# A change to a kernel

A Trainium2 kernel in raw Bass. Each change is traced through the code before it is run; then its result is given, and at the end why.

## The inputs

From the reference program:

~~~python
D_MODEL = 1024
BATCH = 1
SEQ = 256
DEPTH = 2
D_MIX = D_MODEL
D_POOL = D_MIX // 2
POOL_WINDOWS = (2, 4, 8, 16)
N_POOL_GROUPS = len(POOL_WINDOWS)
POOL_GROUP_DIM = D_POOL // N_POOL_GROUPS
D_ATTN = D_MIX - D_POOL
NA_HEAD_DIM = 32
NA_HEADS = D_ATTN // NA_HEAD_DIM
D_IN = D_POOL + 3 * D_ATTN
GRID_W = 64
NA_KH_MAX = 8
NA_KW = 16
D_FF = 4 * D_MODEL
N_EXPERTS = 8
TOP_K = 2
D_FF_EXPERT = (7 * D_MODEL) // 2
MOE_BLOCK = 256
RMS_EPS = 1e-6
N_DENSE = (DEPTH + 1) // 2
N_MOE = DEPTH // 2
kernel_name = 'hybrid_pool_natten_moe_encoder'
_drawn_inputs = setup_inputs
def setup_inputs(seed: int = 0) -> dict:
    key = jax.random.key(seed)
    ks = jax.random.split(key, 17)
    f32 = jnp.float32
    def nrm(k, shape, scale):
        return jax.random.normal(k, shape, f32) * scale
    def gain(k, shape):
        return 1.0 + 0.05 * jax.random.normal(k, shape, f32)
    return {
        'x': nrm(ks[0], (BATCH, SEQ, D_MODEL), 1.0),
        'mix_norm_pre': gain(ks[1], (DEPTH, D_MODEL)),
        'mix_norm_post': gain(ks[2], (DEPTH, D_MODEL)),
        'ffn_norm_pre': gain(ks[3], (DEPTH, D_MODEL)),
        'ffn_norm_post': gain(ks[4], (DEPTH, D_MODEL)),
        'w_in': nrm(ks[5], (DEPTH, D_MODEL, D_IN), D_MODEL ** -0.5),
        'pool_w': nrm(ks[6], (DEPTH, N_POOL_GROUPS, POOL_GROUP_DIM, POOL_GROUP_DIM), POOL_GROUP_DIM ** -0.5),
        'pool_scale': gain(ks[7], (DEPTH, D_POOL)),
        'na_rpb': nrm(ks[8], (DEPTH, NA_HEADS, 2 * NA_KH_MAX - 1, 2 * NA_KW - 1), 0.1),
        'w_out': nrm(ks[9], (DEPTH, D_MIX, D_MODEL), D_MIX ** -0.5),
        'dense_w_gate': nrm(ks[10], (N_DENSE, D_MODEL, D_FF), D_MODEL ** -0.5),
        'dense_w_up': nrm(ks[11], (N_DENSE, D_MODEL, D_FF), D_MODEL ** -0.5),
        'dense_w_down': nrm(ks[12], (N_DENSE, D_FF, D_MODEL), D_FF ** -0.5),
        'moe_router': nrm(ks[13], (N_MOE, D_MODEL, N_EXPERTS), D_MODEL ** -0.5),
        'moe_w_gate': nrm(ks[14], (N_MOE, N_EXPERTS, D_MODEL, D_FF_EXPERT), D_MODEL ** -0.5),
        'moe_w_up': nrm(ks[15], (N_MOE, N_EXPERTS, D_MODEL, D_FF_EXPERT), D_MODEL ** -0.5),
        'moe_w_down': nrm(ks[16], (N_MOE, N_EXPERTS, D_FF_EXPERT, D_MODEL), D_FF_EXPERT ** -0.5),
    }
def setup_inputs(seed=0):
    import zlib
    import numpy as np
    out = dict(_drawn_inputs(seed))
    spreads = {}
    factors = {}
    for name, (base, spread) in spreads.items():
        noise = np.random.default_rng([zlib.crc32(name.encode()), seed]).standard_normal(out[name].shape)
        drawn = base * np.exp(spread * noise) if base else spread * noise
        out[name] = __import__('jax').numpy.asarray(drawn.astype(out[name].dtype))
    for name, factor in factors.items():
        out[name] = (out[name] * factor).astype(out[name].dtype)
    return out
~~~

## The kernel

This version passes the check below. Parts that the changes do not touch are left out, as marked.

~~~python
from contextlib import ExitStack
import concourse.bass as bass
from concourse import mybir
from concourse.alu_op_type import AluOpType as ALU
ACT = mybir.ActivationFunctionType
AX = mybir.AxisListType
F32 = mybir.dt.float32
F32R = mybir.dt.float32r
I32 = mybir.dt.int32
P = 128
D = 1024
DT = D // P
S = 256
NT = S // P
DEPTH = 2
C4 = 512
C2 = 256
HEADS = 16
HD = 32
ROWS, COLS = 4, 64
QC = 32
WIN = 40
WIN0 = 24
KWIN = 16
RPB_H, RPB_R = 15 * 31, 31
# ... lines 26 to 31 left out
NE = 8
CAP = 96
PAIR = 64
ITEM_CAP = (CAP, PAIR, CAP, CAP, PAIR, CAP, CAP, PAIR)
ITEM_RANK = (0, 5, 1, 2, 6, 3, 4, 7)
EXTRA = 5
# ... lines 38 to 40 left out
DJ = D // 4
FT = FH // P
Q = 32
TG = CAP // Q
# ... lines 45 to 66 left out
K_ID, K_TRI, K_ONE = 0, P, 2 * P
# ... lines 68 to 70 left out
K_LT = K_EDGE + 64
# ... lines 72 to 81 left out
def hybrid_encoder(nc, x, mix_pre, mix_post, ffn_pre, ffn_post, w_in, pool_w, pool_scale, rpb,
                   w_out, d_gate, d_up, d_down, router, e_gate, e_up, e_down, consts, out):
    with ExitStack() as ctx:
        def sem(name):
            return ctx.enter_context(nc.semaphore(name))
# ... lines 87 to 109 left out
        pt23 = sb("pt23", [P, 2, D])
        h = sb("h", [P, NT, D])
        hs = sb("hs", [P, NT, D])
# ... lines 113 to 115 left out
        gpost = sb("gpost", [P, D])
# ... lines 117 to 120 left out
        st = sb("st", [P, 64])
# ... lines 122 to 126 left out
        sums = sb("sums", [P, 2, 4])
# ... lines 128 to 135 left out
        pt01 = sb("pt01", [P, 2, D], over="hs")
        assert 4 * RW <= 4 * 2 * D
        rwords = (sb("rwords_a", [P, RW], over="pt23"),
# ... lines 139 to 144 left out
        lgT = sb("lgT", [P, S], over="poolw", skip=4 * (DT * CAP + TG * DJ))
# ... lines 146 to 151 left out
        facc = sb("facc", [P, NT, D], over="prob")
        hid = sb("hid", [P, 2, TG, FJ], over="hT_hi")
        e = hid[:, :, :, :].rearrange("p h s (t r) -> p h s t r", r=Q)
        hidp = sb("hidp", [P, 2, FT, Q], over="hT_hi", skip=4 * 2 * TG * FJ)
        xT = sb("xT", [P, TG, DT, Q], over="poolw")
        y = sb("y", [P, TG, DJ], over="poolw", skip=4 * DT * CAP)
        pickw = sb("pickw", [P, NT, TG * P], over="poolw", skip=4 * (DT * CAP + TG * DJ))
        pick = sb("pick", [P, NT, CAP], over="poolw", skip=4 * (DT * CAP + TG * DJ + NT * TG * P))
        spread = sb("spread", [P, NT, TG, P], over="gpre")
        units = [sb(f"unit{k}", [P, UNIT], over="bias", skip=4 * UNIT * k) for k in range(SLOTS)]
        ident = cst[:, K_ID:K_ID + P]
# ... lines 163 to 172 left out
        before = cst[:, K_LT:K_LT + 64].rearrange("p (e f) -> p e f", e=NE)
# ... lines 174 to 182 left out
        def pt(k):
            t = pt01 if k < 2 else pt23
# ... lines 185 to 195 left out
                else:
                    out_.append((columns_half(src, c), hi.rearrange("p (t n) -> p t n", t=DT),
                                 lo.rearrange("p (t n) -> p t n", t=DT)))
            return out_
        def rows_first(seq):
            j = seq % (MIX_LOADS + DENSE_LOADS)
            return 4 <= j < MIX_LOADS or (j >= MIX_LOADS and DENSE[j - MIX_LOADS][0] == "down")
        pa, pb, pc, pd = (ctx.enter_context(nc.psum_tensor(n, [P, 2 * C4], F32)) for n in ("pa", "pb", "pc", "pd"))
        half_landed = sem("half_landed")
        w_landed = [sem(f"w_landed{i}") for i in range(RING)]
        unit_landed = [sem(f"unit_landed{i}") for i in range(SLOTS)]
        unit_done = sem("unit_done")
        hi_ready = sem("hi_ready")
        split_ready = sem("split_ready")
        half_done = sem("half_done")
# ... lines 211 to 215 left out
        gpost_landed = sem("gpost_landed")
# ... lines 217 to 221 left out
        squares = sem("squares")
# ... lines 223 to 247 left out
        rms_post = sem("rms_post")
        tile0_done = sem("tile0_done")
        h_ready = sem("h_ready")
# ... lines 251 to 275 left out
        spread_tp = sem("spread_tp")
        spread_ready = sem("spread_ready")
# ... lines 278 to 281 left out
        comb_done = sem("comb_done")
        facc_done = sem("facc_done")
# ... lines 284 to 286 left out
        def load_rwords(eng, layer, quarter):
            n = 4 * layer + quarter
            first = layer * HEADS * RPB_H + 4 * quarter * RPB_H + 7 * RPB_R + RPB_R // 2 - 8
            if layer:
                eng.wait_ge(bias_part, 2 * (n - 1))
            for r in range(ROWS):
                src = bass.AP(rpb.tensor, first - RPB_R * r - (QC - 1), [[1, QC], [1, RW]])
                eng.dma_start(word_buffer(layer, quarter)[QC * r:QC * (r + 1), :], src).then_inc(
                    rwords_landed[layer][quarter], 16)
        def window_delta(eng, link, layer, g, bufs):
            w = 2 << g
            src, n = uT[:, g, :], S + 2 * POOL_PAD
            for k in range(g + 1):
                n -= 1 << k
                dst = bufs[k % 2]
                link(eng.tensor_tensor(dst[:, 0:n], src[:, 0:n], src[:, (1 << k):(1 << k) + n], ALU.add))
# ... lines 303 to 305 left out
            link(eng.tensor_scalar(mean, mean, 1.0 / w, None, ALU.mult))
            ends = bass.AP(src, mean.offset, [list(mean.ap[0]), [S - 8, 2], [1, 8]])
            link(eng.tensor_tensor(ends, ends, edge[:, g], ALU.mult))
            return eng.tensor_tensor(delta[:, g, :], mean, uT[:, g, POOL_PAD:POOL_PAD + S], ALU.subtract)
        MH = 2 * MOE0
        def quad(j):
            return slice(Q * j, Q * (j + 1))
        def bank(half, s):
            return (pa, pb, pc)[s][:, half * C4:half * C4 + FJ]
# ... lines 315 to 328 left out
            return (i - NE) * EXTRA_TURNS + (-(-(NE * UNITS - slot) // SLOTS) + u // EXTRA_SLOTS + 1)
        def ends(i):
            return i * 2 - 6
# ... lines 332 to 339 stand in the diff
            sp.dma_start(h[:, :, :], x[0].rearrange("(t p) n -> p t n", p=P)).then_inc(x_landed, 16)
            sp.dma_start(cst[:, :], consts).then_inc(cst_landed, 16)
            def load(seq, src, tiles):
# ... lines 343 to 369 left out
            def load_unit(i, expert, u):
                part, v = u // DT, u % DT
                if part == 2:
# ... lines 373 to 375 left out
                else:
                    src = (e_gate, e_up)[part][0, expert].rearrange("e (t p) n -> p (e t) n", p=P)[:, v, :]
# ... lines 378 to 392 left out
            sp.wait_ge(rms_post, 2 * 3)
# ... lines 394 to 404 left out
            extra = sp.value_load(plan[0:1, 7:8], min_val=0, max_val=EXTRA)
            with sp.Fori(0, EXTRA) as n:
                with sp.If(n < extra):
# ... lines 408 to 411 left out
            for t in range(NT):
                sp.wait_ge(h_ready, 2 * 3 + t + 1)
# ... lines 414 to 416 left out
        def _(pool):
            steps = [0]
            def link(ins):
                steps[0] += 1
                ins.then_inc(pool_step, 1)
                pool.wait_ge(pool_step, steps[0])
# ... lines 423 to 427 left out
            def load_gpost(n):
                src = (mix_post if n % 2 == 0 else ffn_post)[n // 2]
                if n:
                    pool.wait_ge(h_ready, 2 * n)
                pool.dma_start(gpost[:, :], src.partition_broadcast(P)).then_inc(gpost_landed, 16)
            def build_bias(layer):
                for quarter in range(4):
                    pool.wait_ge(rwords_landed[layer][quarter], 64)
                    for b in range(2):
# ... lines 437 to 440 left out
                        first = 8 * (quarter // 2) + quarter % 2
                        pool.tensor_tensor(biasv[:, first:first + 7:2, b], words, m, ALU.add).then_inc(bias_part, 1)
# ... lines 443 to 557 left out
            pool.memset(facc[:, :, :].rearrange("p t n -> p (t n)"), 0.0).then_inc(facc_done, 1)
            plan_items()
        @block.tensor
        def _(pe):
            mm = pe.matmul
# ... lines 563 to 569 left out
            def transposes(n):
                for t in range(NT):
                    pe.wait_ge(hs_ready, 2 * n + t + 1)
                    bank = (pc, pd)[t]
# ... lines 574 to 579 left out
            def mixing(layer):
# ... lines 581 to 615 left out
                def turn(g):
# ... lines 617 to 662 left out
                if layer == 0:
                    pe.wait_ge(rows_landed, 16)
                    pe.transpose(pb[:, 0:8], rows[:, :], ident[0:8, 0:8]).then_inc(cols_tp, 1)
# ... lines 666 to 689 left out
                for g in range(4):
                    ins = mm(pc[:, g * S:(g + 1) * S], poolw[:, g, :], delta[:, g, :], start=True, stop=True)
# ... lines 692 to 696 left out
            def dense():
                h0 = 2 * MIX_LOADS
                for j, (what, b) in enumerate(DENSE):
                    for c in range(2):
                        parts = split_half(h0 + 2 * j + c)
                        if what == "down":
                            parts = [w.rearrange("p (t n) -> p t n", t=2) for w in parts]
                            pe.wait_ge(dhid_ready, 2 * b + c + 1)
                            for t in range(NT):
                                for f in range(2):
                                    still = [a[:, 2 * c + f, t * P:(t + 1) * P] for a in (dhid_hi, dhid_lo)]
                                    for n in range(2):
                                        ins = product((pa, pb)[t][:, n * C4:(n + 1) * C4], still,
# ... lines 710 to 714 left out
                        else:
# ... lines 716 to 718 left out
                            bank = (pc if what == "gate" else pd)[:, c * C4:(c + 1) * C4]
                            for f in range(2):
                                for dt in range(DT):
                                    if (j, c, f, dt) == (0, 0, 0, 4):
                                        pe.wait_ge(hT_ready, 4 * 2)
                                    ins = product(bank[:, f * S:(f + 1) * S], [w[:, dt, f * P:(f + 1) * P] for w in parts],
                                                  (hT_hi[:, dt, :], hT_lo[:, dt, :]), dt == 0, dt == DT - 1)
                        ins.then_inc(half_done, 1)
            def routing():
                pe.wait_ge(router_landed, 16)
                pe.wait_ge(hT_hi_ready, 4 * 3 + 2)
                for half in range(2):
                    if half:
                        pe.wait_ge(hT_ready, 4 * 3 + 2)
                    for j in range(4):
                        dt = 4 * half + j
                        ins = mm(pb[quad(j), 0:S], router_sb[:, dt, :], hT_full[:, dt, :], start=half == 0, stop=half == 1)
                ins.then_inc(logits_done, 1)
                pe.wait_ge(lgT_ready, 1)
                for t in range(NT):
                    ins = mm(pa[:, t * NE:(t + 1) * NE], lgT[:, t * P:(t + 1) * P], quad_sum, start=True, stop=True)
# ... lines 740 to 742 left out
                mm(pa[:, C4:C4 + 1], tri, sel0[:, 0:1], start=True, stop=True)
                mm(pa[:, C4 + 1:C4 + 2], ones, sel0[:, 0:1], start=True, stop=False)
                mm(pa[:, C4 + 1:C4 + 2], tri, sel0[:, 1:2], start=False, stop=True).then_inc(count0_done, 1)
# ... lines 746 to 748 left out
                mm(pb[:, C4:C4 + NE], tri, sel[:, 0], start=True, stop=True)
                mm(pb[:, C4 + NE:C4 + 2 * NE], ones, sel[:, 0], start=True, stop=False)
                mm(pb[:, C4 + NE:C4 + 2 * NE], tri, sel[:, 1], start=False, stop=True)
                mm(pb[:, C4 + 2 * NE:C4 + 3 * NE], ones, sel[:, 0], start=True, stop=False)
                mm(pb[:, C4 + 2 * NE:C4 + 3 * NE], ones, sel[:, 1], start=False, stop=True).then_inc(count_done, 1)
            def gather(i, groups):
                pe.wait_ge(pick_ready, i + 1)
                for s in range(groups):
                    for t in range(NT):
                        for j in range(4):
                            blocks = hs[:, t, :].rearrange("p (b j a) -> p b j a", j=4, a=Q)[:, :, j, :]
# ... lines 760 to 789 stand in the diff
                def landed(u):
                    pe.wait_ge(unit_landed[unit_slot(i, u)], unit_loads(i, u) * 16)
                def project_tokens(dt, u, half, s):
                    w = units[unit_slot(i, u)]
                    for j in range(4):
                        at = half * FH + j * FJ
                        ins = mm(bank(half, s)[quad(j)], xT[:, s, dt, :], w[:, at:at + FJ],
                                 start=dt == 0, stop=dt == DT - 1)
                    return ins
                def project_hidden(half, u, tiles, s):
                    for t in tiles:
                        for j in range(4):
                            at = t * D + j * DJ
                            w = units[unit_slot(i, u + at // UNIT)][:, at % UNIT:at % UNIT + DJ]
                            ins = mm(down_out[s][quad(j)], e[:, half, s, t, :], w, start=half == t == 0 and s != 2,
                                     stop=half == 1 and t == FT - 1, skip_group_check=s == 2)
                    return ins
                if not first:
                    pe.wait_ge(facc_done, ends(i) if extra else i)
                if extra:
                    gather(i, groups)
                pe.wait_ge(x_ready, i + 1)
                for dt in range(DT):
                    landed(dt)
                    for half in range(2):
                        for s in range(groups):
                            if first and dt == 0 and (half, s) == (1, 1):
                                pe.wait_ge(slots_ready, 1)
                            ins = project_tokens(dt, dt, half, s)
# ... lines 819 to 824 stand in the diff
                    for half in range(2):
                        for s in range(groups):
                            if dt == 0:
# ... lines 828 to 832 left out
                if not first:
                    pe.wait_ge(y_act, i)
                for v in range(0, DT, 2):
# ... lines 836 to 838 left out
                    landed(u)
                    for s in range(groups):
                        if v % HALF_UNITS == 0:
# ... lines 842 to 850 stand in the diff
                    ins.then_inc(unit_done, 1)
                    if v == HALF_UNITS and not (last or extra):
                        pe.wait_ge(spread_ready, i + 1)
                        gather(i + 1, after)
# ... lines 855 to 857 left out
                if last or extra:
# ... lines 859 to 868 left out
            for i in range(NE):
                g = [ITEM_CAP[n] // Q for n in (max(i - 1, 0), i)] + [ITEM_CAP[i + 1] // Q if i + 1 < NE else TG]
                expert_item(i, g[1], g[0], g[2], first=i == 0, last=i == NE - 1)
            extra = pe.value_load(plan[0:1, 7:8], min_val=0, max_val=EXTRA)
            with pe.Fori(0, EXTRA) as n:
                with pe.If(n < extra):
                    expert_item(n + NE, TG, TG, TG, extra=True)
        @block.scalar
        def _(act):
            counts = {"split": 0, "squares": 0}
            def split_to(n):
                while counts["split"] < n:
# ... lines 881 to 884 left out
                    elif c == 0 or k == 1:
# ... lines 886 to 889 left out
                    act.activation(hi, src, ACT.Copy).then_inc(hi_ready, 1)
                    counts["split"] += 1
            def rms(dst, src, c):
                counts["squares"] += 1
                s = st[:, c:c + 1]
                act.activation(dst, src, ACT.Square, accum_out=s).then_inc(squares, 1)
                act.wait_ge(squares, counts["squares"])
                return act.activation(s, s, ACT.Sqrt, scale=1.0 / D, bias=cst[:, K_EPS:K_EPS + 1])
            def pre_norm(n):
                for t in range(NT):
                    if n == 0:
                        act.wait_ge(x_landed, 16)
                    else:
                        act.wait_ge(h_ready, 2 * (n - 1) + t + 1)
                    rms(hs[:, t, :], h[:, t, :], 2 * n + t).then_inc(rms_pre, 1)
                for t in range(NT):
                    if n == 3:
                        act.wait_ge(hs_tp, 4 * n + 2 * t + 1)
                        act.activation(hT_full[:, 0:4, t * P:(t + 1) * P],
                                       (pc, pd)[t][:, 0:C4].rearrange("p (a n) -> p a n", a=4),
                                       ACT.Copy).then_inc(hT_hi_ready, 1)
                        continue
                    for k in range(2):
                        act.wait_ge(hs_tp, 4 * n + 2 * t + k + 1)
                        act.activation(hT_hi[:, 4 * k:4 * k + 4, t * P:(t + 1) * P],
                                       (pc, pd)[t][:, k * C4:(k + 1) * C4].rearrange("p (a n) -> p a n", a=4),
                                       ACT.Copy).then_inc(hT_hi_ready, 1)
            def post_norm(n, value):
# ... lines 918 to 931 stand in the diff
                def fill_q():
                    act.wait_ge(half_done, h0 + 1)
                    for m in range(2):
                        dst = qT[:, m, :].rearrange("p (b r c) -> p r b c", b=2, r=ROWS)
                        ins = act.activation(dst, query_order(pc[:, m * S:(m + 1) * S]), ACT.Copy, scale=HD ** -0.5)
                    ins.then_inc(fill_act, 1)
                def fill(f, dst):
                    act.wait_ge(half_done, h0 + f + 1)
                    act.activation(dst, pc[:, 0:C4].rearrange("p (a n) -> p a n", a=2), ACT.Copy).then_inc(fill_act, 1)
# ... lines 941 to 948 left out
                def probs_out(g):
# ... lines 950 to 952 left out
                    act.activation(pt(g % 4)[:, 1], pb[:, C4:2 * C4].rearrange("p (m q) -> p m q", m=4),
                                   ACT.Copy).then_inc(pt_act, 1)
# ... lines 955 to 971 left out
                for b in range(2):
                    act.wait_ge(pv_done, GROUPS * layer + 4 * (b + 1))
                    dst = yaT_hi[:, :, :].rearrange("p e (r c) -> p (e r) c", r=ROWS)[:, :, QC * b:QC * (b + 1)]
                    act.activation(dst, token_order(pd[:, b * C4:(b + 1) * C4]), ACT.Copy).then_inc(yaT_hi_ready, 1)
# ... lines 976 to 979 left out
                for g in range(4):
                    c = 4 * layer + g
                    ins = act.activation(ypT_hi[:, g, :], pc[:, g * S:(g + 1) * S], ACT.Copy, scale=cols[:, c:c + 1])
                ins.then_inc(ypT_hi_ready, 1)
                split_to(h0 + 14 if layer == 0 else h0 + 12)
            def dense():
                h0 = 2 * MIX_LOADS
                for j, (what, b) in enumerate(DENSE):
                    for c in range(2):
                        k = h0 + 2 * j + c
                        split_to(k + 3)
                        if what == "gate":
# ... lines 992 to 994 left out
                            act.activation(dsilu[:, c, :], pc[:, c * C4:(c + 1) * C4], ACT.Silu).then_inc(
                                dsilu_ready, 1)
                        elif what == "up":
                            act.wait_ge(dprod_ready, 2 * b + c + 1)
# ... lines 999 to 1005 stand in the diff
                            act.wait_ge(unit_done, i * UNITS + DT)
                        else:
# ... lines 1008 to 1018 stand in the diff
                if groups == TG:
                    ins = act.activation(y[:, 2, :], down_out[2], ACT.Copy)
                ins.then_inc(y_act, 1)
# ... lines 1022 to 1025 left out
            post_norm(0, 2 * MIX_LOADS)
# ... lines 1027 to 1029 left out
            post_norm(1, 2 * (MIX_LOADS + DENSE_LOADS))
            pre_norm(2)
            mixing(1)
            post_norm(2, MH)
            pre_norm(3)
            act.wait_ge(lshift_ready, 1)
# ... lines 1036 to 1042 stand in the diff
                with act.If(n < extra):
                    expert_item(n + NE, TG, extra=True)
            post_norm(3, extra * 2 + NE)
        @block.vector
        def _(dve):
            counts = {"step": 0, "split": 0}
            def link(ins):
                counts["step"] += 1
                ins.then_inc(dve_step, 1)
                dve.wait_ge(dve_step, counts["step"])
# ... lines 1053 to 1059 left out
            def rms_inverse(c):
                link(dve.reciprocal(st[:, c:c + 1], st[:, c:c + 1]))
            def pre_norm(n):
                dve.wait_ge(gpre_landed, 16 * (n + 1))
                for t in range(NT):
                    dve.wait_ge(rms_pre, 2 * n + t + 1)
                    rms_inverse(2 * n + t)
                    dve.scalar_tensor_tensor(out=hs[:, t, :], in0=h[:, t, :], scalar=st[:, 2 * n + t:2 * n + t + 1],
                                             in1=gpre[:, :], op0=ALU.mult, op1=ALU.mult).then_inc(hs_ready, 1)
                for t in range(NT):
                    if n == 3:
                        dve.wait_ge(hs_tp, 4 * n + 2 * t + 2)
                        dve.tensor_copy(hT_full[:, 4:8, t * P:(t + 1) * P],
                                        (pc, pd)[t][:, C4:2 * C4].rearrange("p (a n) -> p a n", a=4)).then_inc(
                            hT_ready, 1)
                        continue
                    for k in range(2):
                        dve.wait_ge(hT_hi_ready, 4 * n + 2 * t + k + 1)
                        part = (slice(None), slice(4 * k, 4 * k + 4), slice(t * P, (t + 1) * P))
# ... lines 1079 to 1101 stand in the diff
                    dve.wait_ge(half_done, h0 + 2)
                    for m in range(2, 4):
                        dst = qT[:, m, :].rearrange("p (b r c) -> p r b c", b=2, r=ROWS)
                        ins = dve.tensor_scalar(dst, query_order(pc[:, m * S:(m + 1) * S]), HD ** -0.5, None, ALU.mult)
                    ins.then_inc(fill_dve, 1)
                def fill(f, dst):
                    dve.wait_ge(half_done, h0 + f + 1)
                    dve.tensor_copy(dst, pc[:, C4:2 * C4].rearrange("p (a n) -> p a n", a=2)).then_inc(fill_dve, 1)
                def add_bias(g):
# ... lines 1111 to 1120 left out
                    sc = pa[:, :].rearrange("p (m n) -> p m n", m=4)[:, :, 0:ROWS * WIN].rearrange(
                        "p m (i j) -> p m i j", i=ROWS)
                    bs = bias[:, :].rearrange("p (k m b i j) -> p k m b i j", k=4, m=4, b=2, i=ROWS)[:, g % 4, :, b]
                    dve.tensor_tensor(win, sc, bs, ALU.add).then_inc(scored, 1)
# ... lines 1125 to 1127 left out
                    dve.tensor_scalar(nm, nm, -1.0, None, ALU.mult).then_inc(negmax_ready, 1)
                def normalise(g):
# ... lines 1130 to 1133 left out
                    for m in range(4):
                        ins = dve.tensor_scalar(win[:, m], win[:, m], r[:, m:m + 1], None, ALU.mult)
                    ins.then_inc(prob_ready, 1)
                def probs_out(g):
# ... lines 1138 to 1140 left out
                    dve.tensor_copy(pt(g % 4)[:, 0], pb[:, 0:C4].rearrange("p (m q) -> p m q", m=4)).then_inc(
                        pt_dve, 1)
                split_to(h0 + 3)
                if layer == 0:
                    dve.wait_ge(cols_tp, 1)
                    dve.tensor_copy(cols[:, :], pb[:, 0:8]).then_inc(cols_ready, 1)
# ... lines 1147 to 1161 left out
                for b in range(2):
# ... lines 1163 to 1165 left out
                    dve.tensor_tensor(cut[0], token_order(pd[:, b * C4:(b + 1) * C4]), cut[1].bitcast(F32),
# ... lines 1167 to 1179 left out
            def dense():
                h0 = 2 * MIX_LOADS
                for j, (what, b) in enumerate(DENSE):
                    for c in range(2):
                        k = h0 + 2 * j + c
                        split_to(k + 3)
                        if what == "up":
# ... lines 1187 to 1189 left out
                            dve.tensor_tensor(buf, buf, pd[:, c * C4:(c + 1) * C4], ALU.mult).then_inc(dprod_ready, 1)
# ... lines 1191 to 1194 left out
            def routing():
# ... lines 1196 to 1206 left out
                dve.tensor_copy(lgT[:, :], pb[:, 0:S]).then_inc(lgT_ready, 1)
                dve.wait_ge(logits_tp, 1)
                link(dve.tensor_copy(lg, pa[:, 0:16]))
                above, rank0, sel0, cnt0 = f(240, 16), f(68, 2), f(70, 2), f(72, 2)
                link(dve.tensor_tensor(te(above), te(lg), te(lg)[:, :, 0:1].broadcast_to([P, NT, NE]), ALU.is_gt))
                link(dve.tensor_reduce(rank0, te(above), AX.X, ALU.add))
# ... lines 1213 to 1215 left out
                lower = before.unsqueeze(1).broadcast_to([P, NT, NE, NE])
                dve.tensor_tensor(big, other, own, ALU.is_gt)
                link(dve.tensor_tensor(big2, other, own, ALU.is_equal))
                for t in range(NT):
                    ins = dve.tensor_tensor(big2[:, t], big2[:, t], before, ALU.mult)
# ... lines 1221 to 1223 left out
                dve.tensor_copy(cnt0, pa[:, C4:C4 + 2]).then_inc(cur_ready, 1)
                dve.wait_ge(cur_ready, 1)
                for t in range(NT):
                    ins = dve.tensor_scalar(pick[:, t, :], iota[:, 0:CAP], cnt0[:, t:t + 1], sel0[:, t:t + 1],
                                            ALU.is_equal, ALU.mult)
                ins.then_inc(pick_ready, 1)
                link(dve.tensor_tensor(f(256, 128), f(256, 128), f(384, 128), ALU.add))
                dve.tensor_reduce(te(rank), big, AX.X, ALU.add)
# ... lines 1232 to 1237 left out
                link(dve.tensor_tensor(ex, ex, sel, ALU.mult))
                link(dve.tensor_reduce(den, te(ex), AX.X, ALU.add))
                link(dve.reciprocal(den, den))
                link(dve.tensor_tensor(te(gates), te(ex), den.unsqueeze(2).broadcast_to([P, NT, NE]), ALU.mult))
                tokens_in(0, TG)
                dve.wait_ge(count_done, 1)
                link(dve.scalar_tensor_tensor(out=pos, in0=pb[:, C4:C4 + 16], scalar=1.0, in1=sel,
                                              op0=ALU.add, op1=ALU.mult))
                link(dve.tensor_scalar(pos, pos, -1.0, None, ALU.add))
                dve.tensor_copy(item_pos[:, :, 0:1], te(pos)[:, :, 0:1])
                dve.tensor_copy(cnt, pb[:, C4 + 16:C4 + 24])
                dve.tensor_copy(item_gate[:, :, 0:1], te(gates)[:, :, 0:1]).then_inc(slots_ready, 1)
            def make_pick(i, groups):
                n = Q * groups
                for t in range(NT):
                    ins = dve.tensor_scalar(pick[:, t, 0:n], iota[:, 0:n], cur[:, 2, t:t + 1], None, ALU.is_equal)
                ins.then_inc(pick_ready, 1)
            def make_picks(i, groups):
                at, nxt = [slice(n, n + 1) if isinstance(n, int) else bass.ds(n, 1) for n in (i, i + 1)]
                dve.tensor_copy(cur[:, 0, :], item_pos[:, :, at].rearrange("p t i -> p (t i)"))
                dve.tensor_copy(cur[:, 1, :], item_gate[:, :, at].rearrange("p t i -> p (t i)"))
                dve.tensor_copy(cur[:, 2, :], item_pos[:, :, nxt].rearrange("p t i -> p (t i)")).then_inc(cur_ready, 1)
                dve.wait_ge(cur_ready, i + 2)
                slot = iota[:, 0:Q * groups].rearrange("p (s r) -> p s r", s=groups).unsqueeze(2).broadcast_to(
                    [P, groups, 4, Q])
                for t in range(NT):
                    ins = dve.tensor_scalar(pickw[:, t, 0:groups * P].rearrange("p (s j r) -> p s j r", j=4, r=Q), slot,
                                            cur[:, 0, t:t + 1], cur[:, 1, t:t + 1], ALU.is_equal, ALU.mult)
                ins.then_inc(pickw_ready, 1)
            def tokens_in(i, groups):
                dve.wait_ge(gather_done, i + 1)
# ... lines 1269 to 1289 stand in the diff
                n = ready_count(i, half, s, groups)
                dve.wait_ge(silu_done, n)
                if order >= 2:
# ... lines 1293 to 1297 left out
                dve.tensor_tensor(buf.rearrange("p t r -> p r t"),
                                  hid[:, half, s, :].rearrange("p (r t) -> p r t", t=FT),
                                  bank(half, s).rearrange("p (r t) -> p r t", t=FT), ALU.mult).then_inc(
# ... lines 1301 to 1304 left out
            def expert_item(i, groups, after, first=False, last=False, extra=False):
                if extra:
                    combined_end(i - 1)
                    make_pick(i, groups)
                    tokens_in(i, groups)
                if not first:
                    dve.wait_ge(spread_tp, i)
# ... lines 1312 to 1327 stand in the diff
            pre_norm(1)
            dense()
            post_norm(1, 2 * (MIX_LOADS + DENSE_LOADS))
            pre_norm(2)
            mixing(1)
            post_norm(2, MH)
            pre_norm(3)
            routing()
            for i in range(NE):
                if i == NE - 1:
                    dve.wait_ge(plan_ready, 1)
                expert_item(i, ITEM_CAP[i] // Q, ITEM_CAP[i + 1] // Q if i + 1 < NE else TG, first=i == 0,
                            last=i == NE - 1)
            extra = dve.value_load(plan[0:1, 7:8], min_val=0, max_val=EXTRA)
# ... lines 1342 to 1349 stand in the diff
def shape_constants():
    import numpy as np
    c = np.zeros((P, K_ALL), np.float32)
# ... lines 1353 to 1357 left out
    for b in range(2):
        first = np.clip(QC - 1 - p % QC + QC * b - KWIN // 2, 0, COLS - KWIN)[:, None]
        col = WIN0 * b + np.arange(WIN)[None, :]
        seen = (col >= first) & (col < first + KWIN)
# ... lines 1362 to 1369 left out
    c[:, K_SUM:K_SUM + NE] = (p % Q)[:, None] == e[None, :]
# ... lines 1371 to 1374 left out
    c[:, K_CAP:K_CAP + NE] = ITEM_CAP
# ... lines 1376 to 1394 left out
~~~

## The check

Each version is built for the chip and then run in the instruction-level simulator with its race detector on. The run must end, and the outputs must be finite and agree with the reference within bounds. A version can fail by a data race, a semaphore race, a deadlock, NaN or inf, wrong values, a read of memory that it has not written, or a refusal by the build. The simulator fills memory that was never written with NaN and refuses most reads of bytes that still belong to an earlier tile.

## Change 1, to the kernel above

~~~diff
--- before.py
+++ after.py
@@ -332,8 +332,8 @@
         gather_out = (pa[:, 0:DJ], pa[:, C4:C4 + DJ], pa[:, DJ:2 * DJ])
         down_out = (pd[:, 0:DJ], pd[:, C4:C4 + DJ], pd[:, DJ:2 * DJ])
         comb_out = (pb[:, 0:C4], pb[:, C4:2 * C4], pc[:, 0:C4], pc[:, C4:2 * C4])
-        end_out = (tuple(b[:, 0:DJ] for b in comb_out),
-                   (pa[:, 0:DJ], pa[:, C4:C4 + DJ], pd[:, 0:DJ], pd[:, C4:C4 + DJ]))
+        last_out = (pc[:, 0:C4], pc[:, C4:2 * C4], pd[:, 0:C4], pd[:, C4:2 * C4])
+        total = (pc, pb)
         block = ctx.enter_context(nc.Block())
         @block.sync
         def _(sp):
@@ -760,30 +760,36 @@
                             ins = mm(gather_out[s][quad(j)], pick[:, t, Q * s:Q * (s + 1)], blocks,
                                      start=t == 0, stop=t == NT - 1)
                 ins.then_inc(gather_done, 1)
-            def combine(i, groups):
+            def combine(i, groups, outs):
                 pe.wait_ge(y_act, i + 1)
                 pe.wait_ge(spread_ready, i + 1)
                 for t in range(NT):
                     for s in range(groups):
                         for j in range(4):
-                            ins = mm(comb_out[j][:, t * DJ:(t + 1) * DJ], spread[quad(j), t, s, :], y[quad(j), s, :],
+                            ins = mm(outs[j][:, t * DJ:(t + 1) * DJ], spread[quad(j), t, s, :], y[quad(j), s, :],
                                      start=s == 0, stop=s == groups - 1)
                 ins.then_inc(comb_done, 1)
             def combine_end(i, groups):
                 pe.wait_ge(y_act, i + 1)
                 pe.wait_ge(spread_ready, i + 1)
-                pe.wait_ge(facc_done, ends(i))
-                for t in range(NT):
+                for turn in range(2):
                     for s in range(groups):
                         for j in range(4):
-                            ins = mm(end_out[t][j], spread[quad(j), t, s, :], y[quad(j), s, :],
-                                     start=s == 0, stop=s == groups - 1)
-                    ins.then_inc(comb_done, 1)
-            def turn_picks(i, groups):
+                            t = (turn + j) % 2
+                            ins = mm(total[t][:, j * DJ:(j + 1) * DJ], spread[quad(j), t, s, :], y[quad(j), s, :],
+                                     start=False, stop=turn == 1 and s == groups - 1, skip_group_check=True)
+                ins.then_inc(comb_done, 2)
+            def sum_so_far(i):
+                pe.wait_ge(facc_done, ends(i))
+                for t in range(NT):
+                    for j in range(2):
+                        mm(total[t][:, j * C4:(j + 1) * C4], ident, facc[:, t, j * C4:(j + 1) * C4],
+                           start=True, stop=False, skip_group_check=True)
+            def turn_picks(i, groups, bank):
                 pe.wait_ge(pickw_ready, i + 1)
                 for t in range(NT):
                     for s in range(groups):
-                        ins = pe.transpose(pa[:, t * C4 + s * P:t * C4 + (s + 1) * P], pickw[:, t, s * P:(s + 1) * P],
+                        ins = pe.transpose(bank[:, t * C4 + s * P:t * C4 + (s + 1) * P], pickw[:, t, s * P:(s + 1) * P],
                                            ident)
                 ins.then_inc(spread_tp, 1)
             def expert_item(i, groups, before, after, first=False, last=False, extra=False):
@@ -819,6 +825,11 @@
                             if dt == DT - 1 and (half, s) != (1, groups - 1):
                                 ins.then_inc(gate_done, count_step(half, s, groups))
                     ins.then_inc(unit_done, 1)
+                    if last and dt == 1:
+                        combine(i - 1, before, last_out)
+                    if last and dt == 3:
+                        pe.wait_ge(facc_done, i + 1)
+                        turn_picks(i, groups, pc)
                 for dt in range(DT):
                     u = DT + dt
                     landed(u)
@@ -842,9 +853,13 @@
                             pe.wait_ge(e_ready, ready_count(i, half, s, groups))
                         project_hidden(half, h0, range(row, row + 3), s)
                     if v == HALF_UNITS:
-                        if not (first or extra):
-                            combine(i - 1, before)
-                        turn_picks(i, groups)
+                        if last or extra:
+                            pe.wait_ge(spread_ready, i if extra else i + 1)
+                            sum_so_far(i)
+                        elif not first:
+                            combine(i - 1, before, comb_out)
+                        if not last:
+                            turn_picks(i, groups, pa)
                     landed(u + 1)
                     for s in range(groups):
                         ins = project_hidden(half, h0, range(row + 3, row + 4), s)
@@ -918,14 +933,14 @@
                 act.preload_act_table(ACT.Sqrt)
                 for t in range(NT):
                     if n == 3:
-                        act.wait_ge(facc_done, value + t + 1)
+                        act.wait_ge(comb_done, value + 1)
                     elif t == 0:
                         act.wait_ge(tile0_done, n + 1)
                     else:
                         act.wait_ge(half_done, value)
                     if n == 1:
                         act.wait_ge(bias_part, 8 * DEPTH)
-                    src = facc[:, t, :] if n == 3 else (pa, pb)[t][:, :]
+                    src = (total if n == 3 else (pa, pb))[t][:, :]
                     rms(pt23[:, t, :], src, 8 + 2 * n + t).then_inc(rms_post, 1)
             def mixing(layer):
                 h0 = 2 * mixing_first_load(layer)
@@ -999,7 +1014,15 @@
                             act.activation(dhid_hi[:, 2 * c:2 * c + 2, :],
                                            dsilu[:, c, :].rearrange("p (f n) -> p f n", f=2), ACT.Copy).then_inc(
                                 dhid_hi_ready, 1)
-            def expert_item(i, groups, first=False, extra=False):
+            def spread_in(i, groups, bank, combined_before):
+                act.wait_ge(spread_tp, i + 1)
+                if combined_before is not None:
+                    act.wait_ge(comb_done, combined_before)
+                act.activation(spread[:, :, 0:groups, :], bank[:, :].rearrange("p (t s n) -> p t s n", t=NT, n=P)[
+                    :, :, 0:groups, :], ACT.Copy).then_inc(spread_ready, 1)
+            def expert_item(i, groups, first=False, last=False, extra=False):
+                if last:
+                    spread_in(i, groups, pc, i)
                 for half in range(2):
                     for s in range(groups):
                         if (half, s) == (1, groups - 1):
@@ -1008,11 +1031,8 @@
                             act.wait_ge(gate_done, i * PARTS + bank_count(half, s, groups))
                         act.activation(hid[:, half, s, :], bank(half, s), ACT.Silu).then_inc(
                             silu_done, bank_step(s, groups))
-                act.wait_ge(spread_tp, i + 1)
-                if not first:
-                    act.wait_ge(comb_done, ends(i) - 1 if extra else i)
-                act.activation(spread[:, :, 0:groups, :], pa[:, :].rearrange("p (t s n) -> p t s n", t=NT, n=P)[
-                    :, :, 0:groups, :], ACT.Copy).then_inc(spread_ready, 1)
+                if not last:
+                    spread_in(i, groups, pa, None if first else ends(i) - 1 if extra else i)
                 act.wait_ge(unit_done, i * UNITS + UNITS)
                 both = pd[:, :].rearrange("p (b n) -> p b n", b=2)[:, :, 0:DJ]
                 ins = act.activation(y[:, 0:2, :], both, ACT.Copy)
@@ -1036,7 +1056,7 @@
             act.activation(rt[:, 48:64], rt[:, 32:48], ACT.Exp).then_inc(lexp_done, 1)
             act.preload_act_table(ACT.Silu)
             for i in range(NE):
-                expert_item(i, ITEM_CAP[i] // Q, first=i == 0)
+                expert_item(i, ITEM_CAP[i] // Q, first=i == 0, last=i == NE - 1)
             act.wait_ge(plan_ready, 1)
             extra = act.value_load(plan[0:1, 7:8], min_val=0, max_val=EXTRA)
             with act.Fori(0, EXTRA) as n:
@@ -1079,23 +1099,29 @@
                         dve.tensor_tensor(hT_lo[part],
                                           (pc, pd)[t][:, k * C4:(k + 1) * C4].rearrange("p (a n) -> p a n", a=4),
                                           hT_hi[part].bitcast(F32), ALU.subtract).then_inc(hT_ready, 1)
+            def residual(n, t):
+                dve.wait_ge(rms_post, 2 * n + t + 1)
+                rms_inverse(8 + 2 * n + t)
+                dve.scalar_tensor_tensor(out=h[:, t, :], in0=hs[:, t, :], scalar=st[:, 8 + 2 * n + t:9 + 2 * n + t],
+                                         in1=h[:, t, :], op0=ALU.mult, op1=ALU.add).then_inc(h_ready, 1)
             def post_norm(n, value):
                 dve.wait_ge(gpost_landed, 16 * (n + 1))
                 for t in range(NT):
-                    if n == 3:
-                        dve.wait_ge(facc_done, value + t + 1)
-                    elif t == 0:
+                    if t == 0:
                         dve.wait_ge(tile0_done, n + 1)
                     else:
                         dve.wait_ge(half_done, value)
-                    if n < 3:
-                        dve.wait_ge(squares, 4 * n + 3 + t)
-                    src = facc[:, t, :] if n == 3 else (pa, pb)[t][:, :]
-                    link(dve.tensor_tensor(hs[:, t, :], src, gpost[:, :], ALU.mult))
-                    dve.wait_ge(rms_post, 2 * n + t + 1)
-                    rms_inverse(8 + 2 * n + t)
-                    dve.scalar_tensor_tensor(out=h[:, t, :], in0=hs[:, t, :], scalar=st[:, 8 + 2 * n + t:9 + 2 * n + t],
-                                             in1=h[:, t, :], op0=ALU.mult, op1=ALU.add).then_inc(h_ready, 1)
+                    dve.wait_ge(squares, 4 * n + 3 + t)
+                    link(dve.tensor_tensor(hs[:, t, :], (pa, pb)[t][:, :], gpost[:, :], ALU.mult))
+                    residual(n, t)
+            def last_norm(value):
+                dve.wait_ge(comb_done, value + 1)
+                dve.wait_ge(gpost_landed, 16 * 4)
+                for t in range(NT):
+                    ins = dve.tensor_tensor(hs[:, t, :], total[t][:, :], gpost[:, :], ALU.mult)
+                link(ins)
+                for t in range(NT):
+                    residual(3, t)
             def mixing(layer):
                 h0 = 2 * mixing_first_load(layer)
                 def fill_q():
@@ -1269,21 +1295,17 @@
                 for s in range(groups):
                     ins = dve.transpose(xT[:, s, :, :].rearrange("p t r -> p (t r)"), gather_out[s])
                 ins.then_inc(x_ready, 1)
-            def combined(i):
+            def combined(i, outs):
                 dve.wait_ge(comb_done, i + 1)
                 dve.wait_ge(facc_done, i + 1)
                 for j in range(4):
                     part = facc[:, :, j * DJ:(j + 1) * DJ]
-                    ins = dve.tensor_tensor(part, part, comb_out[j].rearrange("p (t n) -> p t n", t=NT), ALU.add)
+                    ins = dve.tensor_tensor(part, part, outs[j].rearrange("p (t n) -> p t n", t=NT), ALU.add)
                 ins.then_inc(facc_done, 1)
             def combined_end(i):
-                for t in range(NT):
-                    dve.wait_ge(comb_done, ends(i) + t)
-                    dve.wait_ge(facc_done, ends(i) + t)
-                    for j in range(4):
-                        part = facc[:, t, j * DJ:(j + 1) * DJ]
-                        ins = dve.tensor_tensor(part, part, end_out[t][j], ALU.add)
-                    ins.then_inc(facc_done, 1)
+                dve.wait_ge(comb_done, ends(i) + 1)
+                for t in range(NT):
+                    dve.tensor_copy(facc[:, t, :], total[t][:, :]).then_inc(facc_done, 1)
             def hidden(i, half, s, groups):
                 order = half * groups + s
                 buf = hidp[:, order % 2]
@@ -1312,16 +1334,21 @@
                     dve.wait_ge(e_ready, i * BANKS)
                 dve.wait_ge(gather_done, i + 1)
                 dve.wait_ge(items_ready, 2)
+                if last:
+                    make_picks(i, groups)
+                    combined(i - 1, last_out)
                 for half in range(2):
                     for s in range(groups):
                         hidden(i, half, s, groups)
+                if last:
+                    return
                 make_picks(i, groups)
-                if not (last or extra):
-                    make_pick(i + 1, after)
-                if not (first or extra):
-                    combined(i - 1)
-                if not (last or extra):
-                    tokens_in(i + 1, after)
+                if extra:
+                    return
+                make_pick(i + 1, after)
+                if not first:
+                    combined(i - 1, comb_out)
+                tokens_in(i + 1, after)
             pre_norm(0)
             mixing(0)
             post_norm(0, 2 * MIX_LOADS)
@@ -1342,8 +1369,7 @@
             with dve.Fori(0, EXTRA) as n:
                 with dve.If(n < extra):
                     expert_item(n + NE, TG, TG, extra=True)
-            combined_end(extra + (NE - 1))
-            post_norm(3, extra * 2 + NE)
+            last_norm(extra * 2 + NE)
 _INS = ['x', 'mix_norm_pre', 'mix_norm_post', 'ffn_norm_pre', 'ffn_norm_post', 'w_in', 'pool_w', 'pool_scale',
         'na_rpb', 'w_out', 'dense_w_gate', 'dense_w_up', 'dense_w_down', 'moe_router', 'moe_w_gate', 'moe_w_up',
         'moe_w_down']
~~~

### Trace

1. The diff in order.
 - Names: `end_out` goes; `last_out` (both banks of pc and pd) and `total = (pc, pb)` come.
 - PE helpers: `combine` takes its banks; `combine_end` accumulates into `total` in two turns and adds 2 to `comb_done`; `sum_so_far` loads facc into `total` through `ident`; `turn_picks` takes a bank.
 - PE item: the last item does `combine(i - 1)` at gate dt 1 and `turn_picks` into pc at dt 3. At v == HALF_UNITS the last and extra items call `sum_so_far`.
 - ACT: `post_norm(3)` waits on `comb_done` and reads `total`. `spread_in` is split out, and the last item runs it first.
 - DVE: `residual` and `last_norm` are new, `combined` takes banks, and `combined_end` copies `total` into facc. The last item runs `make_picks` and `combined` first. The tail is `last_norm(extra * 2 + NE)`.

2. Semaphore totals. `facc_done` is 1 from the memset, and `combined(0..5)` in items 1 to 6 bring it to 7. `combined(6)` in item 7 waits for 7 and makes 8. `sum_so_far(7)` waits for `ends(7)` = 8, which is met. `comb_done` is 7 after `combine(6)` and 9 after the end of item 7, taking lines 859-868 (left out) to call `combine_end`. `combined_end(7)` waits for 9 and adds two to `facc_done`, giving 10 = `ends(8)`. With extra = 0, `last_norm(8)` waits for 9; with extra = 5 it waits for 19 = 9 + 10. The counts agree.

3. Could item 7 deadlock on its early combine? PE reaches dt 1 with `x_ready` 8 from item 6's `tokens_in(7)`. `combine(6)` needs `y_act` 7 and `spread_ready` 7, both produced by ACT's item 6. DVE in item 7 needs `spread_tp` 7, then runs `make_picks(7)` and `combined(6)` without needing any gate result. PE's `facc_done >= 8` at dt 3 is therefore reachable. `turn_picks` raises `spread_tp` to 8, and ACT's `spread_in(7, ..., pc, 7)` follows. No cycle appears.

4. Are pc and pd free for `last_out`? Item 7 has 64 // 32 = 2 groups, so `bank(half, s)` uses pa and pb only. PE's `facc_done >= 7` at item entry ends the earlier reads of pc by `combined(5)`. `y_act` 7 ends ACT's reads of pd. The down projection rewrites pd only after dt 3, whose wait for 8 follows `combined(6, last_out)`. That same wait protects pc before the transposes.

5. Is spread overwritten too early, or pickw read early? `spread_in` waits for `comb_done >= 7`, so `combine(6)` has finished with spread. `make_picks(7)` waits for `cur_ready` 9 (1 from routing, 8 from items 0..7), and DVE has already waited for `plan_ready` and for `spread_tp` 7. PE waits for `pickw_ready` 8. Those places hold.

6. `sum_so_far` at v = HALF_UNITS. The `e_ready` waits come first, once per group, so DVE has finished multiplying from pa, pb and pc. For item 7, `spread_ready >= 8` also ends ACT's read of pc. In extra items, which have three groups, pc is likewise released by `e_ready`. Turning then uses pa and the down projection uses pd, so `total` survives until `combine_end`. For later extra items, the wait for `ends(i)` at entry puts DVE's copies before new gate results reach pb and pc.

7. Accumulation. Four `start=True` identity matmuls each cover one whole 512-column bank, which sets all its written bits. The additions use `start=False`, so no first flag clears a neighbour. Stops: turn 1 writes `total[1]` for j 0 and 2, and `total[0]` for j 1 and 3, so each of the four banks gets a final stop. The other column halves never receive one, under `skip_group_check=True`. The values come out as facc plus all four quads.

8. Row tiles. K is 32 in `spread[quad(j)...]`. Within one turn, j = 0..3 go to pc bank 0, pb bank 0, pc bank 1 and pb bank 1, all distinct. At the turn boundary, j = 1 ends on pb bank 0 and, three matmuls later, j = 0 starts on that bank from another row tile with no wait. The Trainium skill's PSUM page says different row tiles must not access one bank at the same time. Matmuls complete in order, but different row groups overlap, so this is a possible narrow conflict. Whether the detector models it is not shown.

9. The final norm. The removed waits were `facc_done` for n == 3, `tile0_done`/`half_done` for the rest, and `if n < 3: dve.wait_ge(squares, 4 * n + 3 + t)`. For n < 3 the last one remains. With n = 0, t = 0 it is 3: two pre-norm squares plus this tile's square. DVE therefore reads pa only after ACT's Square has read it. Previously n == 3 read facc in SBUF and needed no such ordering.

10. What orders the two readers of `total` now? ACT runs `act.wait_ge(comb_done, value + 1)` and then `rms(pt23[:, t, :], src, ...)` with `src` = pc for t = 0. DVE runs `dve.wait_ge(comb_done, value + 1)`, waits for `gpost_landed` 64, and then `dve.tensor_tensor(hs[:, t, :], total[t][:, :], gpost[:, :], ALU.mult)` on pc. With extra = 0 both wait for 9 and are released by the same increment. Neither waits for the other.

11. Does a later line close it? In `last_norm`, `rms_post` is awaited only inside `residual`, after both multiplies and `link(ins)`. `squares` is not awaited in `last_norm` at all. `gpost_landed` concerns a DMA that becomes ready after `h_ready` 6, long before, so it gives no order against ACT. ACT has no wait on `dve_step`. Both engines then walk all 128 partitions of pc banks 0 and 1, followed by pb. The Trainium skill's PSUM page says ScalarE and VectorE reading one bank and quadrant at once raise a collision, reads against reads included, and that the readers mostly get wrong data. The suspicion stands.

12. The same test on nearby reads. In `combined_end` DVE copies `total` while ACT reads no pc or pb: its next Silu needs gate results, which follow `facc_done` at `ends(i)`. `combined(6)` reads pc and pd while ACT waits on `spread_tp`, which needs `facc_done` 8. Operand legality: each multiply has one PSUM input and one SBUF input, and the copies are fp32.

13. Weighing. Counts, lifetimes and accumulation hold. The row-tile turn boundary is possible but narrow. The unordered ACT and DVE reads of pc and pb in the last norm occur whatever `extra` is, and both engines start from one increment. The forecast is a PSUM bank conflict, reported as a data race, first met at pc in `last_norm` against ACT's Square. Doubt remains over how the detector treats two reads, though the retained `squares` wait for n < 3 has no other evident purpose.

Verdict before the run: it fails with a data race (chance of passing: 14 in 100).

### Result

The version failed with a data race.

~~~text
PsumBankConflict: PSUM bank conflict (core 0): PE WRITE(pb) and the earlier PE WRITE(pb) both use PSUM bank 2, partitions 0-31, and nothing orders them: the earlier instruction is PE instruction #8703 and engine PE is only synchronized with PE instructions through #8697. PSUM collision: two Tensor Engine matmuls from different row tiles (stationary operands at SBUF partitions 32 and 0, tiling mode 32x128) write the same PSUM bank quadrant (partitions 0-127 and 0-127) without ordering. The PE array runs different row tiles of one tiling mode concurrently; on trn2 this is NRT error 1004 (PSUM_COLLISION) at 4 or more fp32 columns per matmul and silently wrong sums at 1-2 columns.
Prior Instruction I-10991 :  PE Matmult out=[dt.float32@pb_set+256:[[1024, 128], [1, 256]]] in=[dt.float32@y_103_set+24832:[[768, 32], [1, 256]], dt.float32@spread_106_set+25088:[[768, 32], [1, 128]]] start_tensor_calc=False stop_tensor_calc=False tile_size=(32, 128) tile_position=(32, 0) 
Current Instruction I-10994 :  PE Matmult out=[dt.float32@pb_set:[[1024, 128], [1, 256]]] in=[dt.float32@y_103_set:[[768, 32], [1, 256]], dt.float32@spread_106_set+384:[[768, 32], [1, 128]]] start_tensor_calc=False stop_tensor_calc=False tile_size=(32, 128) tile_position=(0, 0) 
~~~

## Trying a fix

Step 8 found this fault: `I-10991` is turn 0's last j = 1 write (`pb_set+256`, row tile 32), `I-10994` turn 1's first j = 0 write (row tile 0), in bank 2. PE must wait for turn 0's completion. Step 10's unordered readers need `squares` waits.

~~~diff
--- before.py
+++ after.py
@@ -779,5 +779,7 @@
                             ins = mm(total[t][:, j * DJ:(j + 1) * DJ], spread[quad(j), t, s, :], y[quad(j), s, :],
                                      start=False, stop=turn == 1 and s == groups - 1, skip_group_check=True)
-                ins.then_inc(comb_done, 2)
+                    ins.then_inc(comb_done, 1)
+                    if turn == 0:
+                        pe.wait_ge(comb_done, ends(i))
             def sum_so_far(i):
                 pe.wait_ge(facc_done, ends(i))
@@ -1119,4 +1121,5 @@
                 dve.wait_ge(gpost_landed, 16 * 4)
                 for t in range(NT):
+                    dve.wait_ge(squares, 15 + t)
                     ins = dve.tensor_tensor(hs[:, t, :], total[t][:, :], gpost[:, :], ALU.mult)
                 link(ins)
~~~

`comb_done` enters `combine_end(i)` at `ends(i) - 1`, so turn 0 makes exactly `ends(i)` and PE's wait orders every bank exchange; turn 1 keeps the old total. The `squares` waits, 15 then 16, put ACT's read of each half of `total` before DVE's, and ACT needs nothing from DVE there. The remaining risk is a hidden fault in the left-out lines or in the extra items. Chance of passing: 85 in 100.

The patched version passed the check.

The pass confirms the turn-boundary fault and its cure: PE's wait on `comb_done` lets turn 0 land before another row tile takes its bank. It gives up the overlap across that boundary and keeps the change otherwise. The PE hunk was not run without the `squares` hunk, so neither the second fault nor its cure is proven by a run; the patched version was not run on a chip. The printed code shows no further place to mend.

## Why change 1 failed

The deciding rule is on the Trainium skill's PSUM page: different row tiles must not write one bank at once, and software must order them. Completion in issue order is not that ordering. Before the change each `end_out[t][j]` had a bank of its own, so no bank passed between the row tiles of one `combine_end`. The page reports error 1004 at four or more fp32 columns; these writes have 256, so a chip is exposed too.

The trace in hindsight. The verdict was right, but rested mainly on a cause that the message does not report. Step 8 found the reported pair, then called it "a possible narrow conflict"; it lies at the turn boundary of each `combine_end`, and the checker models it. Step 13 ranked it below the norm reads: "first met at pc in `last_norm`" is false, since the check stopped earlier, at PE's writes to pb.

Step 9 lists "`tile0_done`/`half_done` for the rest" as removed; both waits stay in `post_norm` for n < 3.

The second fault of steps 10 and 11, ACT and DVE reading `total` unordered, follows from the code, but no run shows it: the first message does not name it, and the patched version already carries `dve.wait_ge(squares, 15 + t)`.

Step 2 rested on left-out lines for the `combine_end` call; the message shows its matmuls.

To carry over. When matmuls from different row tiles of the array (K below 128) write PSUM, list the bank, the 32-partition quadrants and the row tile of each, across every loop boundary. Within one tiling mode, require one row tile per bank and quadrant, or, where the row tile changes, a wait for the earlier matmul's completion or an explicit drain.
